# Multi-layer transformer forward pass with weights streamed through a ring

A Trainium2 kernel in raw Bass, and a series of changes to it. Each change is traced through the code, then its result is given.

The kernel runs one 256-token sequence through several mixer layers (recurrent-style, banded, memory, sliding-window and forget-gate attention, and a convolution) and six feed-forward blocks. SP streams the weights as 260 numbered slots into the three places of `raw`; for each slot ACT copies a high part into `w_hi` and the vector engine subtracts to get `w_lo`, and PE forms each product from three matmuls over high and low parts. The counters `raw_landed`, `hi_done`, `lo_done` and `w_used` carry a slot from DMA to ACT to the vector engine to PE and free its place for reuse. Each feed-forward block has 11 steps of gate, up and down slots, with the steps after the first in `Fori` loops; ACT and the vector engine keep the last step of the final block outside the loop, because there are no further slots to split ahead.

## The inputs

The reference program's inputs, by name, type and shape:

~~~text
x: float32 [1, 256, 1024]
mem: float32 [1, 256, 1024]
norm_mix_g: float32 [2, 1024]
norm_ffn_g: float32 [2, 1024]
a_w_in: float32 [1, 1024, 3336]
a_gate_b: float32 [1, 8]
a_conv_w: float32 [1, 4, 1536]
a_conv_b: float32 [1, 1536]
a_head_g: float32 [1, 768]
a_w_out: float32 [1, 1024, 1024]
kv_norm_g: float32 [1024]
w_kv: float32 [1024, 1536]
b_w_in: float32 [1, 1024, 1024]
b_rel_bias: float32 [1, 12, 192]
b_w_out: float32 [1, 1024, 1024]
mem_w_kv: float32 [2, 1024, 512]
ffn_w_up: float32 [2, 1024, 5632]
ffn_conv_w: float32 [2, 3, 2816]
ffn_conv_b: float32 [2, 2816]
ffn_w_down: float32 [2, 2816, 1024]
final_g: float32 [1024]
norm_g_2: float32 [2, 6, 1024]
ffn_w_gate_2: float32 [2, 2, 1024, 2816]
ffn_w_up_2: float32 [2, 2, 1024, 2816]
ffn_w_down_2: float32 [2, 2, 2816, 1024]
ab_w_in_2: float32 [1, 1024, 1792]
conv_w_2: float32 [1, 31, 512]
conv_b_2: float32 [1, 512]
conv_ln_g_2: float32 [1, 512]
conv_ln_b_2: float32 [1, 512]
swa_sinks_2: float32 [1, 8]
ab_w_out_2: float32 [1, 1024, 1024]
fox_w_in_2: float32 [1, 1024, 3088]
fox_b_f_2: float32 [1, 16]
fox_w_out_2: float32 [1, 1024, 1024]
~~~

## The kernel

This version passes the check below. Parts that the changes do not touch are left out, as marked.

~~~python
from contextlib import ExitStack
import concourse.bass as bass
from concourse import mybir
F32 = mybir.dt.float32
F32R = mybir.dt.float32r
BF16 = mybir.dt.bfloat16
ALU = mybir.AluOpType
ACT = mybir.ActivationFunctionType
AXX = mybir.AxisListType.X
P = 128
D = 1024
NCH = D // P
SEQ = 256
NTB = SEQ // P
COLS = 256
RING = 3
SLOTW = NCH * COLS
EPS = 1e-6
DFF = 2816
STEPS = DFF // COLS
FCH = DFF // P
A_WIDTH = 768
A_HEADS = 4
A_DH = A_WIDTH // A_HEADS
A_CONV = 4
ACH = A_WIDTH // P
VA = A_DH + 1
DH = 64
B_HEADS = 12
REL = 192
MAX_REL = 128
CHUNK = 64
MEM_HEADS = 4
MCH = 2
CONV_K = 31
CCH = 4
SWA_HQ = 8
FOX_H = 16
WINDOW = 128
NEG = -1e30
CAUSAL = 3 * P
T_MEM = 0
T_AQK = T_MEM + 4
T_AV = T_AQK + 6
T_AO = T_AV + 3
T_AQM = T_AO + 3
T_AOUT = T_AQM + 1
T_FF0 = T_AOUT + 4
FFN_SLOTS = 3 * STEPS
T_KV = T_FF0 + FFN_SLOTS
T_BIN = T_KV + 6
T_BOUT = T_BIN + 4
T_FF1 = T_BOUT + 4
T_FF2 = T_FF1 + FFN_SLOTS
T_AB = T_FF2 + FFN_SLOTS
T_ABOUT = T_AB + 7
T_FF3 = T_ABOUT + 4
T_FF4 = T_FF3 + FFN_SLOTS
T_FOX = T_FF4 + FFN_SLOTS
T_FOXOUT = T_FOX + 12
T_FF5 = T_FOXOUT + 4
SLOTS = T_FF5 + FFN_SLOTS
FFN_AT = [T_FF0, T_FF1, T_FF2, T_FF3, T_FF4, T_FF5]
PARAM_TILES = 5
C_MIX, C_FFN, C_KV, C_FINAL, C_ACW, C_ACB, C_AHG = 0, 16, 32, 40, 48, 96, 108
C_NG2, C_LNG, C_LNB = 128, 224, 228
C_FCW = [256, 384]
C_FCB = [256 + 66, 384 + 66]
C_CW, C_CB = 512, 636
def a_head_rows(h):
    at, left, out = h * A_DH, A_DH, []
    while left:
        n = min(left, P - at % P)
        out.append((at // P, at % P, n))
        at, left = at + n, left - n
    return out
def softmax_heads():
    return {
        "a_mem": [("mem0", h, 6 + h // 2) for h in range(MEM_HEADS)],
        "band": [("band", h, h // 2) for h in range(B_HEADS)] + [("mem1", h, 6 + h // 2) for h in range(MEM_HEADS)],
        "swa": [("swa", h, 4 + h // 2) for h in range(SWA_HQ)],
        "fox": [("fox", h, h // 2) for h in range(FOX_H)],
    }
HEADS = softmax_heads()
HEAD0 = {"a_mem": 0, "band": 4, "swa": 20, "fox": 28}
def build(nc, x, mem, norm_mix_g, norm_ffn_g, a_w_in, a_gate_b, a_conv_w, a_conv_b, a_head_g, a_w_out,
# ... lines 87 to 91 left out
    with ctx:
        def sb(name, shape, dt=F32):
            return ctx.enter_context(nc.sbuf_tensor(name, shape, dt))
        def sem(name):
            return ctx.enter_context(nc.semaphore(name))
# ... lines 97 to 101 left out
        act_lo = sb("act_lo", [P, NCH, SEQ], F32R)
        nrm = sb("nrm", [P, NCH, SEQ])
        rstd = sb("rstd", [P, SEQ])
        gate_acc = sb("gate_acc", [P, 2, SEQ])
        gate_act = sb("gate_act", [P, 2, SEQ])
        hid = sb("hid", [P, 2, SEQ])
        hid_hi = sb("hid_hi", [P, 2, SEQ], F32R)
# ... lines 109 to 132 left out
        nsink8 = sb("nsink8", [P, SWA_HQ])
        gw = sb("gw", [P, NCH, FOX_H])
        gw_hi = sb("gw_hi", [P, NCH, FOX_H], F32R)
        gw_lo = sb("gw_lo", [P, NCH, FOX_H], F32R)
# ... lines 137 to 147 left out
        tab_dram = nc.dram_tensor("tab_dram", [B_HEADS, 512], F32, kind="Internal").ap()
        oT = aux[:, 0:ACH * SEQ].rearrange("p (c t) -> p c t", c=ACH)
        hm = aux[:, ACH * SEQ:ACH * SEQ + NTB * A_WIDTH].rearrange("p (b f) -> p b f", b=NTB)
        relb = aux[:, :].rearrange("p (h k) -> p h k", h=B_HEADS)
        PADW = CONV_K - 1 + SEQ
# ... lines 153 to 159 left out
        acc = [ctx.enter_context(nc.psum_tensor(f"acc{j}", [P, 512], F32)) for j in range(4)]
        pj = [ctx.enter_context(nc.psum_tensor(f"pj{j}", [P, 512], F32)) for j in range(RING)]
        st = ctx.enter_context(nc.psum_tensor("st", [P, 512], F32))
        raw_landed = [sem(f"raw_landed{r}") for r in range(RING)]
        hi_done = sem("hi_done")
        lo_done = sem("lo_done")
        w_used = sem("w_used")
# ... lines 167 to 170 left out
        small_in = sem("small_in")
        gw_in = sem("gw_in")
        consts = sem("consts")
        vec_const = sem("vec_const")
# ... lines 175 to 254 left out
        def cols(c0, c=0, n=1):
            return par[:, c0 + c:c0 + c + n]
# ... lines 257 to 262 left out
                counts[who] += 1
                evac_of[t] = (who, counts[who])
        def evacuated(eng, t):
            who, n = evac_of[t]
            eng.wait_ge(evac_act if who == "A" else evac_dve, n)
        def up_view(w):
            return w.rearrange("(c p) n -> p c n", p=P)
        @block.sync
        def _(sp):
            def load(base, src, i=0):
                r = base % RING
                if base >= RING:
                    if not isinstance(i, int):
                        sp.wait_ge(hi_done, base - RING)
                    sp.wait_ge(lo_done, base + RING * i - RING + 1)
                dst = raw[:, r, :].rearrange("p (c n) -> p c n", c=src.shape[1])
                sp.dma_start(dst, src).then_inc(raw_landed[r], 16)
            def project(first, w, starts):
                v = up_view(w)
                for j, n0 in enumerate(starts):
                    load(first + j, v[:, :, n0:n0 + COLS])
            def ffn(t0, w_gate, g0, w_up, u0, w_down):
                gv, uv = up_view(w_gate), up_view(w_up)
                dv = w_down.rearrange("(s c p) n -> s p c n", c=2, p=P)
                load(t0, gv[:, :, g0:g0 + COLS])
                load(t0 + 1, uv[:, :, u0:u0 + COLS])
                with sp.Fori(1, STEPS) as i:
                    load(t0 - 1, gv[:, :, bass.ds(i * COLS + g0, COLS)], i)
                    load(t0, uv[:, :, bass.ds(i * COLS + u0, COLS)], i)
                    load(t0 + 1, w_down[bass.ds((i - 1) * COLS, COLS), :].rearrange("(c p) n -> p c n", p=P), i)
                load(t0 + RING * STEPS - 1, dv[STEPS - 1])
            def even(n, start=0, step=COLS):
                return [start + step * j for j in range(n)]
            sp.dma_start(qk[:, 0:8, :].rearrange("p (b c) t -> p b (c t)", b=NTB),
                         mem[0].rearrange("(b p) d -> p b d", p=P)).then_inc(tokens_in[0], 16)
            project(T_MEM, mem_w_kv[0], even(2))
            load(T_MEM + 2, up_view(mem_w_kv[1])[:, :, 0:COLS])
            sp.dma_start(qk[:, 8:16, :].rearrange("p (b c) t -> p b (c t)", b=NTB),
                         x[0].rearrange("(b p) d -> p b d", p=P)).then_inc(tokens_in[1], 16)
            load(T_MEM + 3, up_view(mem_w_kv[1])[:, :, COLS:2 * COLS])
            sp.dma_start(gw[:, :, 0:8], up_view(a_w_in[0])[:, :, 3072:3080]).then_inc(gw_in, 16)
            project(T_AQK, a_w_in[0], even(6 + 3 + 3) + [4 * A_WIDTH + 2 * A_HEADS])
            sp.wait_ge(tabr_ready, 1)
            sp.dma_start(tab_dram, tabr[:, :]).then_inc(tab_out, 16)
            project(T_AOUT, a_w_out[0], even(4))
            ffn(T_FF0, ffn_w_up[0], DFF, ffn_w_up[0], 0, ffn_w_down[0])
            sp.wait_ge(x_ready, 2 * NCH)
            sp.wait_ge(tab_out, 16)
            sp.dma_start(relb[:, :, 0:P],
                         bass.AP(tensor=tab_dram.tensor, offset=P, ap=[[1, P], [512, B_HEADS], [1, P]])).then_inc(relb_in, 16)
            sp.dma_start(relb[:, :, P:CAUSAL],
                         bass.AP(tensor=tab_dram.tensor, offset=0, ap=[[1, P], [512, B_HEADS], [1, 2 * P]])).then_inc(relb_in, 16)
            sp.dma_start(gw[:, :, :], up_view(fox_w_in_2[0])[:, :, 3072:3088]).then_inc(gw_in, 16)
            project(T_KV, w_kv, even(6))
            project(T_BIN, b_w_in[0], even(4))
            project(T_BOUT, b_w_out[0], even(4))
            ffn(T_FF1, ffn_w_up[1], DFF, ffn_w_up[1], 0, ffn_w_down[1])
            ffn(T_FF2, ffn_w_gate_2[0, 0], 0, ffn_w_up_2[0, 0], 0, ffn_w_down_2[0, 0])
            project(T_AB, ab_w_in_2[0], [512, 768, 0, 256, 1024, 1280, 1536])
            load(T_ABOUT, up_view(ab_w_out_2[0])[:, :, 0:COLS])
            load(T_ABOUT + 1, up_view(ab_w_out_2[0])[:, :, COLS:2 * COLS])
            sp.wait_ge(k_ready, 1)
            sp.dma_start(kswap[0:64, :], qk[64:128, 4, :]).then_inc(kswap_in, 16)
            sp.dma_start(kswap[64:128, :], qk[0:64, 4, :]).then_inc(kswap_in, 16)
            load(T_ABOUT + 2, up_view(ab_w_out_2[0])[:, :, 2 * COLS:3 * COLS])
            load(T_ABOUT + 3, up_view(ab_w_out_2[0])[:, :, 3 * COLS:4 * COLS])
            ffn(T_FF3, ffn_w_gate_2[0, 1], 0, ffn_w_up_2[0, 1], 0, ffn_w_down_2[0, 1])
            ffn(T_FF4, ffn_w_gate_2[1, 0], 0, ffn_w_up_2[1, 0], 0, ffn_w_down_2[1, 0])
# ... lines 331 to 333 left out
            for b in range(NTB):
                sp.wait_ge(out_sb, 2 * (b + 1))
                sp.dma_start(out[0, b * P:(b + 1) * P, :],
                             qk[:, 4 * b:4 * b + 4, :].rearrange("p c t -> p (c t)")).then_inc(stored, 16)
            sp.wait_ge(stored, 16 * NTB)
        @block.gpsimd
        def _(pool):
# ... lines 341 to 356 left out
            nc.gpsimd.memset(cum[:, :, :], 0.0)
            nc.gpsimd.memset(vaug[:, :, :, A_DH:VA], 1.0)
            nc.gpsimd.iota(dist[:, 0:P], [[-1, P]], base=0, channel_multiplier=1, allow_small_or_imprecise_dtypes=True)
            nc.gpsimd.iota(dist[:, P:CAUSAL], [[-1, 2 * P]], base=P, channel_multiplier=1,
                           allow_small_or_imprecise_dtypes=True).then_inc(consts, 1)
            pool.wait_ge(consts, 3)
            for src, tile, at, n in rows:
                dims = "abc"[:len(src.shape) - 1]
                v = src.rearrange(f"{' '.join(dims)} (r q) -> ({' '.join(dims)} r) q".replace("()", ""), q=P) if dims else \
                    src.rearrange("(r q) -> r q", q=P)
                pool.dma_start(prow[at:at + n, tile, :], v).then_inc(params_in, 16)
            def spread(vec, n):
                return bass.AP(tensor=vec.tensor, offset=vec.offset, ap=[[0, P], [1, n]])
            pool.dma_start(gate_b[:, :], spread(a_gate_b, 8)).then_inc(small_in, 16)
            pool.dma_start(fox_b[:, :], spread(fox_b_f_2, FOX_H)).then_inc(small_in, 16)
            pool.dma_start(sink[:, :], spread(swa_sinks_2, SWA_HQ)).then_inc(small_in, 16)
            pool.dma_start(tab[:, :], b_rel_bias[0]).then_inc(small_in, 16)
            nc.gpsimd.affine_select(out=ident[:, :], in_=ident[:, :], compare_op=ALU.not_equal, fill=1.0,
                                    base=0, pattern=[[-1, P]], channel_multiplier=1).then_inc(consts, 1)
            nc.gpsimd.affine_select(out=turn8[:, :], in_=turn8[:, :], compare_op=ALU.not_equal, fill=DH ** 0.5,
                                    base=1 - P, pattern=[[1, P]], channel_multiplier=1).then_inc(consts, 1)
            nc.gpsimd.affine_select(out=tri[:, 0:P], in_=tri[:, 0:P], compare_op=ALU.is_ge, fill=0.0,
                                    base=0, pattern=[[1, P]], channel_multiplier=-1).then_inc(consts, 1)
            nc.gpsimd.affine_select(out=sel[:, :, :], in_=sel[:, :, :], compare_op=ALU.not_equal, fill=1.0,
                                    base=0, pattern=[[-1, FOX_H], [0, P]], channel_multiplier=1).then_inc(consts, 1)
            nc.gpsimd.affine_select(out=causal[:, :].rearrange("p (a k) -> p a k", a=3)[:, 0:3:2, :],
                                    in_=causal[:, :].rearrange("p (a k) -> p a k", a=3)[:, 0:3:2, :],
                                    compare_op=ALU.is_ge, fill=NEG, base=0, pattern=[[0, 2], [-1, P]],
                                    channel_multiplier=1).then_inc(consts, 1)
            dv = dist[:, :].rearrange("p (a k) -> p a k", a=3)[:, 0:3:2, :]
# ... lines 387 to 390 left out
            for h in range(A_HEADS):
                pool.wait_ge(ml_e, h + 1)
                ev = s_sb[:, h % 2, 0:CAUSAL].rearrange("p (a k) -> p a k", a=3)[:, 0:3:2, :]
                nc.gpsimd.affine_select(out=ev, in_=ev, compare_op=ALU.is_ge, fill=0.0, base=0,
                                        pattern=[[0, 2], [1, P]], channel_multiplier=-1).then_inc(ml_mask, 1)
            pool.wait_ge(relb_in, 32)
            for half in (0, 2):
                v = relb[CHUNK:P, :, half * P + CHUNK:(half + 1) * P]
                ins = nc.gpsimd.memset(v, NEG)
            ins.then_inc(vec_const, 1)
            pool.wait_ge(x_ready, 4 * NCH)
            nc.gpsimd.memset(apad[:, :, 0:CONV_K - 1], 0.0).then_inc(vec_const, 1)
        @block.scalar
        def _(act):
            def split_hi(base, i=0):
                if isinstance(i, int) and base + RING * i >= SLOTS:
                    return
                r = base % RING
                act.wait_ge(raw_landed[r], 16 * (base // RING + i) + 16)
                if base >= RING:
                    act.wait_ge(w_used, base + RING * i - RING + 1)
                nc.scalar.copy(w_hi[:, r, :], raw[:, r, :]).then_inc(hi_done, 1)
            def deviation(n):
                act.wait_ge(stat, n + 1)
                nc.scalar.activation(rstd[:, :], st[:, 0:SEQ], ACT.Sqrt, bias=eps[:, :]).then_inc(std_done, 1)
            def squares(n, u):
                for c in range(NCH):
                    act.wait_ge(x_ready, NCH * u + c + 1)
                    nc.scalar.activation(nrm[:, c, :], xT[:, c, :], ACT.Square).then_inc(sq_done, 1)
                deviation(n)
            def post_squares(n, t_last):
                act.wait_ge(w_used, t_last + 1)
                for j in range(4):
                    nc.scalar.activation(nrm[:, 2 * j:2 * j + 2, :], acc[j][:, :], ACT.Square).then_inc(sq_done, 2)
                deviation(n)
            def apply_hi(a):
                for c in range(NCH):
                    act.wait_ge(xn_done, NCH * a + c + 1)
                    nc.scalar.copy(act_hi[:, c, :], nrm[:, c, :]).then_inc(act_hi_done, 1)
            def ffn(f, conv):
                t0 = FFN_AT[f]
                def gate(t, s, i=0):
                    split_hi(t + 2, i)
                    bank = pj[t % RING]
                    act.wait_ge(w_used, t + RING * i + 1)
                    if conv:
                        act.wait_ge(ff_act, STEPS * f + s) if f or not isinstance(s, int) else act.wait_ge(qk_act, ACH)
                        for j in range(2):
                            w2 = par[:, bass.ds(C_FCW[f] + 2 * FCH + 2 * s + j, 1)]
                            bb = par[:, bass.ds(C_FCB[f] + 2 * s + j, 1)]
                            nc.scalar.activation(gate_acc[:, j, :], bank[:, j * SEQ:(j + 1) * SEQ], ACT.Identity,
                                                 bias=bb, scale=w2).then_inc(ff_gate, 1)
                        act.wait_ge(ff_conv, STEPS * f + s + 1)
                    if f or not isinstance(s, int):
                        act.wait_ge(ff_hid, STEPS * f + s)
                    src = gate_acc[:, :, :] if conv else bank[:, :].rearrange("p (j t) -> p j t", j=2)
                    nc.scalar.activation(gate_act[:, :, :], src, ACT.Silu).then_inc(ff_act, 1)
                def up_hi(s):
                    act.wait_ge(ff_hid, STEPS * f + s + 1)
                    nc.scalar.copy(hid_hi[:, :, :], hid[:, :, :]).then_inc(ff_hi, 1)
                gate(t0, 0)
                split_hi(t0 + 3)
                up_hi(0)
                def one(i):
                    gate(t0 - 1, i, i)
                    split_hi(t0 + 2, i)
                    split_hi(t0 + 3, i)
                    act.wait_ge(w_used, t0 + 2 + RING * i)
                    up_hi(i)
                alone = t0 + FFN_SLOTS == SLOTS
                with act.Fori(1, STEPS - alone) as i:
                    one(i)
                if alone:
                    one(STEPS - 1)
                split_hi(t0 + RING * STEPS + 1)
            def projection(first, n, take=None):
                for t in range(first, first + n):
                    split_hi(t + 2)
                    if take:
                        act.wait_ge(w_used, t + 1)
                        take(t, t - first)
            def exps(phase, n):
                kind, h, _ = HEADS[phase][n]
                g = HEAD0[phase] + n
                src = pj[g % 2] if kind[:3] in ("mem", "ban") else s_sb[:, g % 2, :]
                act.wait_ge(h_max, g + 1)
# ... lines 477 to 485 left out
            def pt_copy(phase, n):
                kind, h, _ = HEADS[phase][n]
                g = HEAD0[phase] + n
                width = 512 if kind.startswith("mem") else CAUSAL
                act.wait_ge(h_pt, g + 1)
                if g >= 2:
                    act.wait_ge(h_o, g - 1)
                nc.scalar.copy(pt_sb[:, g % 2, 0:width], acc[g % 2][:, 0:width]).then_inc(h_ptc, 1)
            def o_hi(phase, n):
                g = HEAD0[phase] + n
                if n % 2 == 1:
                    c = HEADS[phase][n][2]
                    act.wait_ge(h_o, g + 1)
                    nc.scalar.copy(act_hi[:, c, :], acc[2 + g // 2 % 2][:, 0:SEQ]).then_inc(h_ohi, 1)
            def attention(phase):
                heads = len(HEADS[phase])
                for n in range(heads + 3):
                    if n < heads:
                        exps(phase, n)
                    if 1 <= n <= heads:
                        pt_copy(phase, n - 1)
                    if 2 <= n < heads + 2:
                        o_hi(phase, n - 2)
            def log_sigmoid(n, k):
                act.wait_ge(gates_z, n)
                nc.scalar.activation(lf_sb[:, :, 0:k], za_sb[:, :, 0:k], ACT.Exp, scale=-1.0).then_inc(gates_e, 1)
                act.wait_ge(gates_e, 2 * n - 1)
                nc.scalar.activation(za_sb[:, :, 0:k], lf_sb[:, :, 0:k], ACT.Ln, bias=1.0).then_inc(gates_e, 1)
# ... lines 514 to 518 left out
            projection(T_MEM, 4)
            act.wait_ge(gw_in, 16)
            nc.scalar.copy(gw_hi[:, :, 0:8], gw[:, :, 0:8]).then_inc(gw_split, 1)
            squares(0, 0)
            act.wait_ge(w_used, T_MEM + 4)
# ... lines 524 to 533 left out
            def take_o(t, j):
                nc.scalar.activation(oT[:, 2 * j:2 * j + 2, :], pj[t % RING][:, :], ACT.Sigmoid).then_inc(evac_act, 1)
            projection(T_AQK, 6, take_qk)
            projection(T_AV, 3)
            projection(T_AO, 3, take_o)
            projection(T_AQM, 1)
            log_sigmoid(1, 4)
            act.wait_ge(gates_mm, 1)
            nc.scalar.activation(emm[:, :, :], emm[:, :, :], ACT.Exp, scale=-1.0).then_inc(gates_em, 1)
            for h in range(A_HEADS):
                act.wait_ge(ml_x, h + 1)
                nc.scalar.activation(s_sb[:, h % 2, 0:CAUSAL], p_sb[:, h % 2, 0:CAUSAL], ACT.Exp).then_inc(ml_e, 1)
            for h in range(A_HEADS):
                act.wait_ge(ml_h, h + 1)
                for b in range(NTB):
                    ins = nc.scalar.activation(nrm[:, 2 * h + b, 0:A_DH], hm[:, b, h * A_DH:(h + 1) * A_DH], ACT.Square,
                                               accum_out=small[:, 0, 2 * h + b:2 * h + b + 1])
                ins.then_inc(ml_ss, 1)
            act.wait_ge(ml_ss, A_HEADS)
            nc.scalar.activation(small[:, 1, :], small[:, 0, :], ACT.Sqrt, bias=eps[:, :], scale=1.0 / A_DH).then_inc(ml_std, 1)
            for c in range(ACH):
                act.wait_ge(ml_y, c + 1)
                nc.scalar.copy(act_hi[:, c, :], nrm[:, c, :]).then_inc(ml_yhi, 1)
            attention("a_mem")
            projection(T_AOUT, 4)
            squares(1, 1)
            apply_hi(1)
            ffn(0, True)
# ... lines 562 to 575 left out
            ffn(2, False)
            post_squares(6, T_FF2 + FFN_SLOTS - 1)
            squares(7, 6)
            apply_hi(6)
            def take_gate(t, j):
                nc.scalar.activation(csg[:, 2 * j:2 * j + 2, :], pj[t % RING][:, :], ACT.Sigmoid).then_inc(evac_act, 1)
                if j == 1:
                    pass
# ... lines 584 to 587 left out
            for c in range(CCH):
                nc.scalar.activation(nrm[:, c, :], cv[:, c, :], ACT.Square).then_inc(cv_sq, 1)
            act.wait_ge(cv_var, 1)
            nc.scalar.activation(rstd[:, :], st[:, SEQ:2 * SEQ], ACT.Sqrt, bias=eps[:, :]).then_inc(cv_std, 1)
            for c in range(CCH):
                act.wait_ge(cv_z, 1)
                nc.scalar.activation(nrm[:, c, :], cv[:, c, :], ACT.Silu, bias=cols(C_LNB, c),
                                     scale=cols(C_LNG, c)).then_inc(cv_silu, 1)
                act.wait_ge(cv_silu, c + 1)
                nc.scalar.copy(act_hi[:, c, :], nrm[:, c, :]).then_inc(cv_hi, 1)
            projection(T_ABOUT, 4)
            post_squares(8, T_ABOUT + 3)
            squares(9, 7)
            apply_hi(7)
            ffn(3, False)
            post_squares(10, T_FF3 + FFN_SLOTS - 1)
            squares(11, 8)
            apply_hi(8)
            ffn(4, False)
            post_squares(12, T_FF4 + FFN_SLOTS - 1)
            squares(13, 9)
            apply_hi(9)
            act.wait_ge(gw_in, 32)
            nc.scalar.copy(gw_hi[:, :, :], gw[:, :, :]).then_inc(gw_split, 1)
            projection(T_FOX, 12)
            log_sigmoid(2, FOX_H)
# ... lines 614 to 618 left out
            ffn(5, False)
            post_squares(16, T_FF5 + FFN_SLOTS - 1)
            for b in range(NTB):
                for q in range(2):
                    act.wait_ge(out_t, 2 * b + q + 1)
                    nc.scalar.copy(qk[:, 4 * b + 2 * q:4 * b + 2 * q + 2, :], acc[2 * b + q][:, :]).then_inc(out_sb, 1)
        @block.vector
        def _(dve):
            chain = [0]
            def step(ins):
                chain[0] += 1
                ins.then_inc(dve_step, 1)
                dve.wait_ge(dve_step, chain[0])
            def split_lo(base, i=0):
                if isinstance(i, int) and base + RING * i >= SLOTS:
                    return
                r = base % RING
                dve.wait_ge(hi_done, base + RING * i + 1)
                nc.vector.tensor_tensor(w_lo[:, r, :], raw[:, r, :], w_hi[:, r, :], ALU.subtract).then_inc(lo_done, 1)
            def deviation(n):
                dve.wait_ge(std_done, n + 1)
                step(nc.vector.reciprocal(rstd[:, :], rstd[:, :]))
            def apply(a, col):
                for c in range(NCH + 1):
                    if c < NCH:
                        nc.vector.scalar_tensor_tensor(out=nrm[:, c, :], in0=xT[:, c, :], scalar=cols(col, c),
                                                       in1=rstd[:, :], op0=ALU.mult, op1=ALU.mult).then_inc(xn_done, 1)
                    if c >= 1:
                        dve.wait_ge(act_hi_done, NCH * a + c)
                        nc.vector.tensor_tensor(act_lo[:, c - 1, :], nrm[:, c - 1, :], act_hi[:, c - 1, :],
                                                ALU.subtract).then_inc(act_lo_done, 1)
            def residual(t_last):
                dve.wait_ge(w_used, t_last + 1)
                for j in range(4):
                    xs = xT[:, 2 * j:2 * j + 2, :].rearrange("p c t -> p (c t)")
                    nc.vector.tensor_tensor(xs, acc[j][:, :], xs, ALU.add).then_inc(x_ready, 2)
            def post(n, t_last, col, factor):
                deviation(n)
                for c in range(NCH):
                    ins = nc.vector.scalar_tensor_tensor(
                        out=nrm[:, c, :], in0=acc[c // 2][:, c % 2 * SEQ:(c % 2 + 1) * SEQ], scalar=cols(col, c),
                        in1=rstd[:, :], op0=ALU.mult, op1=ALU.mult)
                    if c % 2:
                        step(ins)
                        xs = xT[:, c - 1:c + 1, :]
                        nc.vector.scalar_tensor_tensor(out=xs, in0=nrm[:, c - 1:c + 1, :], scalar=factor, in1=xs,
                                                       op0=ALU.mult, op1=ALU.add).then_inc(x_ready, 2)
            def ffn(f, conv):
                t0 = FFN_AT[f]
                def gate(t, s, i=0):
                    split_lo(t + 2, i)
                    if conv:
                        bank = pj[t % RING]
                        dve.wait_ge(ff_gate, 2 * STEPS * f + 2 * s + 2)
                        for back in (1, 2):
                            if back == 2:
                                dve.wait_ge(ff_tap, STEPS * f + s + 1)
                            for j in range(2):
                                wt = par[:, bass.ds(C_FCW[f] + (2 - back) * FCH + 2 * s + j, 1)]
                                ins = nc.vector.scalar_tensor_tensor(
                                    out=gate_acc[:, j, back:SEQ], in0=bank[:, j * SEQ:(j + 1) * SEQ - back], scalar=wt,
                                    in1=gate_acc[:, j, back:SEQ], op0=ALU.mult, op1=ALU.add)
                            ins.then_inc(ff_tap if back == 1 else ff_conv, 1)
                def up(t, s, i=0):
                    if f or not isinstance(s, int):
                        dve.wait_ge(ff_lo, STEPS * f + s)
                    dve.wait_ge(ff_act, STEPS * f + s + 1)
                    dve.wait_ge(w_used, t + RING * i + 1)
                    nc.vector.tensor_tensor(hid[:, :, :], gate_act[:, :, :],
                                            pj[t % RING][:, :].rearrange("p (j t) -> p j t", j=2), ALU.mult).then_inc(ff_hid, 1)
                def hid_part(s):
                    dve.wait_ge(ff_hi, STEPS * f + s + 1)
                    nc.vector.tensor_tensor(hid_lo[:, :, :], hid[:, :, :], hid_hi[:, :, :], ALU.subtract).then_inc(ff_lo, 1)
                gate(t0, 0)
                split_lo(t0 + 3)
                up(t0 + 1, 0)
                hid_part(0)
                def one(i):
                    gate(t0 - 1, i, i)
                    split_lo(t0 + 2, i)
                    up(t0, i, i)
                    split_lo(t0 + 3, i)
                    hid_part(i)
                alone = t0 + FFN_SLOTS == SLOTS
                with dve.Fori(1, STEPS - alone) as i:
                    one(i)
                if alone:
                    one(STEPS - 1)
                split_lo(t0 + RING * STEPS + 1)
            def projection(first, n, take=None):
                for t in range(first, first + n):
                    split_lo(t + 2)
                    if take:
                        dve.wait_ge(w_used, t + 1)
                        take(t, t - first)
            def copy_out(dst):
                def take(t, j):
                    nc.vector.tensor_copy(dst(j), pj[t % RING][:, :].rearrange("p (a n) -> p a n", a=2)).then_inc(evac_dve, 1)
                return take
            def scores(phase, n):
# ... lines 719 to 760 left out
            def o_lo(phase, n):
                g = HEAD0[phase] + n
                if n % 2 == 1:
                    c = HEADS[phase][n][2]
                    dve.wait_ge(h_ohi, (g + 1) // 2)
                    nc.vector.tensor_tensor(act_lo[:, c, :], acc[2 + g // 2 % 2][:, 0:SEQ], act_hi[:, c, :],
                                            ALU.subtract).then_inc(h_olo, 1)
# ... lines 768 to 808 left out
            def take_mem(t, j):
                dst = mv[:, j // 2, :, :] if j % 2 else mk[:, j // 2, :, :]
                nc.vector.tensor_copy(dst, pj[t % RING][:, :].rearrange("p (a n) -> p a n", a=2)).then_inc(evac_dve, 1)
            projection(T_MEM, 4, take_mem)
            dve.wait_ge(gw_split, 1)
            nc.vector.tensor_tensor(gw_lo[:, :, 0:8], gw[:, :, 0:8], gw_hi[:, :, 0:8], ALU.subtract).then_inc(gw_split, 1)
            dve.wait_ge(par_ready, 1)
            deviation(0)
# ... lines 817 to 830 left out
            def take_v(t, j):
                at, left = j * COLS, COLS
                while left:
                    h, e = at // A_DH, at % A_DH
                    n = min(left, A_DH - e)
                    off = at - j * COLS
                    ins = nc.vector.tensor_copy(vaug[:, :, h, e:e + n],
                                                pj[t % RING][:, :].rearrange("p (a n) -> p a n", a=2)[:, :, off:off + n])
                    at, left = at + n, left - n
                ins.then_inc(evac_dve, 1)
# ... lines 841 to 859 left out
            def decays(h):
                dve.wait_ge(ml_bc, h + 1)
                if h >= 2:
                    dve.wait_ge(ml_e, h - 1)
                bc = pj[h % 2]
                nc.vector.tensor_scalar(p_sb[:, h % 2, 0:SEQ], bc[:, 0:SEQ], a_tok[:, 0, h:h + 1], 0.0, ALU.add, ALU.min)
                nc.vector.tensor_scalar(p_sb[:, h % 2, SEQ:CAUSAL], bc[:, P:SEQ], a_tok[:, 1, h:h + 1], 0.0, ALU.add,
                                        ALU.min).then_inc(ml_x, 1)
            def weigh(h):
                dve.wait_ge(ml_mask, h + 1)
                dve.wait_ge(ml_s, h + 1)
                if h >= 2:
                    dve.wait_ge(ml_num, h - 1)
                nc.vector.scalar_tensor_tensor(out=pt_sb[:, h % 2, 0:CAUSAL], in0=acc[h % 2][:, 0:CAUSAL], scalar=A_DH ** -0.5,
                                               in1=s_sb[:, h % 2, 0:CAUSAL], op0=ALU.mult, op1=ALU.mult).then_inc(ml_p, 1)
            def divide(h):
                dve.wait_ge(ml_num, h + 1)
                num = acc[2 + h % 2][:, 0:2 * VA].rearrange("p (b e) -> p b e", b=2)
                den = small[:, 1, 2 * h:2 * h + 2]
                ps = num[:, :, A_DH:VA].rearrange("p b e -> p (b e)")
                step(nc.vector.scalar_tensor_tensor(out=den, in0=ps, scalar=-1.0, in1=emm[:, :, h:h + 1].rearrange("p b e -> p (b e)"),
                                                    op0=ALU.mult, op1=ALU.max))
                step(nc.vector.tensor_tensor(den, ps, den, ALU.max))
                step(nc.vector.reciprocal(den, den))
                for b in range(NTB):
                    ins = nc.vector.tensor_scalar(hm[:, b, h * A_DH:(h + 1) * A_DH], num[:, b, 0:A_DH], den[:, b:b + 1], None,
                                                  ALU.mult)
                ins.then_inc(ml_h, 1)
# ... lines 888 to 898 left out
            for h in range(A_HEADS):
                for b in range(NTB):
                    hs = hm[:, b, h * A_DH:(h + 1) * A_DH]
                    ins = nc.vector.tensor_scalar(hs, hs, small[:, 1, 2 * h + b:2 * h + b + 1], None, ALU.mult)
            ins.then_inc(ml_hn, 1)
            for c in range(ACH + 1):
                if c < ACH:
                    dve.wait_ge(ml_t, c + 1)
                    if c == 0:
                        dve.wait_ge(evac_act, 3)
                    nc.vector.scalar_tensor_tensor(out=nrm[:, c, :], in0=pj[c % 2][:, 0:SEQ], scalar=cols(C_AHG, c),
                                                   in1=oT[:, c, :], op0=ALU.mult, op1=ALU.mult).then_inc(ml_y, 1)
                if c >= 1:
                    dve.wait_ge(ml_yhi, c)
                    nc.vector.tensor_tensor(act_lo[:, c - 1, :], nrm[:, c - 1, :], act_hi[:, c - 1, :],
                                            ALU.subtract).then_inc(ml_ylo, 1)
            attention("a_mem")
# ... lines 916 to 919 left out
            ffn(0, True)
            residual(T_FF0 + FFN_SLOTS - 1)
            deviation(2)
            apply(2, C_KV)
# ... lines 924 to 945 left out
            def take_u(t, j):
                if j == 0:
                    dve.wait_ge(evac_act, 5)
                nc.vector.tensor_tensor(apad[:, 2 * j:2 * j + 2, CONV_K - 1:], pj[t % RING][:, :].rearrange("p (a n) -> p a n", a=2),
                                        csg[:, 2 * j:2 * j + 2, :], ALU.mult).then_inc(evac_dve, 1)
            def take_kv(t, j):
                nc.vector.tensor_copy(qk[:, 4, :], pj[t % RING][:, 0:SEQ]).then_inc(k_ready, 1)
                nc.vector.tensor_copy(vtok[:, :, 0:P], pj[t % RING][:, SEQ:].rearrange("p (a n) -> p a n", a=2)).then_inc(evac_dve, 1)
# ... lines 954 to 959 left out
            def tap(c, j):
                src = apad[:, c, j:j + SEQ]
                if j == 0:
                    nc.vector.tensor_scalar(cv[:, c, :], src, cols(C_CW, c), cols(C_CB, c), ALU.mult, ALU.add).then_inc(cv_y, 1)
                else:
                    dve.wait_ge(cv_y, CCH * (j - 1) + c + 1)
                    nc.vector.scalar_tensor_tensor(out=cv[:, c, :], in0=src, scalar=cols(C_CW, 4 * j + c), in1=cv[:, c, :],
                                                   op0=ALU.mult, op1=ALU.add).then_inc(cv_y, 1)
            def some_taps(n):
                for _ in range(2):
                    if taps:
                        tap(*taps.pop(0))
# ... lines 972 to 984 left out
            for c in range(CCH):
                dve.wait_ge(cv_hi, c + 1)
                nc.vector.tensor_tensor(act_lo[:, c, :], nrm[:, c, :], act_hi[:, c, :], ALU.subtract).then_inc(cv_lo, 1)
            projection(T_ABOUT, 4)
            post(8, T_ABOUT + 3, C_NG2 + 24, 1.0)
# ... lines 990 to 999 left out
            dve.wait_ge(gw_split, 3)
            nc.vector.tensor_tensor(gw_lo[:, :, :], gw[:, :, :], gw_hi[:, :, :], ALU.subtract).then_inc(gw_split, 1)
            projection(T_FOX, 8, copy_out(lambda j: qk[:, 2 * j:2 * j + 2, :]))
            projection(T_FOX + 8, 4, copy_out(lambda j: vtok[:, :, j * COLS:(j + 1) * COLS]))
# ... lines 1004 to 1017 left out
        def _(pe):
            def three(dst, w, a, start, stop):
                nc.tensor.matmul(dst, w[0], a[0], start=start, stop=False, skip_group_check=True)
                nc.tensor.matmul(dst, w[0], a[1], start=False, stop=False, skip_group_check=True)
                return nc.tensor.matmul(dst, w[1], a[0], start=False, stop=stop, skip_group_check=True)
            def weights(base, lo, n=P):
                r = base % RING
                return w_hi[:, r, lo:lo + n], w_lo[:, r, lo:lo + n]
            def acts(k, lo=0, n=SEQ):
                return act_hi[:, k, lo:lo + n], act_lo[:, k, lo:lo + n]
            def slot_ready(base, i=0):
                pe.wait_ge(lo_done, base + RING * i + 1)
            def feature_major(base, bank, i=0, first_use=None, widths=2):
# ... lines 1031 to 1037 left out
                return ins
            def token_major(base, bank, i=0, first_use=None, lo=0, n=COLS, at=0, ready=True):
                if ready:
                    slot_ready(base, i)
# ... lines 1042 to 1048 left out
            def down(base, i=0):
                slot_ready(base, i)
                for k in range(2):
                    for c in range(NCH):
                        ins = three(acc[c // 2][:, c % 2 * SEQ:(c % 2 + 1) * SEQ], weights(base, k * D + c * P),
                                    (hid_hi[:, k, :], hid_lo[:, k, :]), start=False, stop=False)
                ins.then_inc(w_used, 1)
            def statistics(n, w=mean_w):
                for c in range(NCH):
                    pe.wait_ge(sq_done, NCH * n + c + 1)
                    ins = nc.tensor.matmul(st[:, 0:SEQ], w[:, :], nrm[:, c, :], start=c == 0, stop=c == NCH - 1)
                ins.then_inc(stat, 1)
            def applied(a):
                return lambda k: pe.wait_ge(act_lo_done, NCH * a + k + 1)
            def ffn(f, a, u):
# ... lines 1064 to 1069 left out
                with pe.Fori(1, STEPS) as i:
                    pe.wait_ge(ff_act, STEPS * f + i)
                    feature_major(t0 - 1, pj[(t0 - 1) % RING], i).then_inc(w_used, 1)
                    pe.wait_ge(ff_hid, STEPS * f + i)
                    feature_major(t0, pj[t0 % RING], i).then_inc(w_used, 1)
                    pe.wait_ge(ff_lo, STEPS * f + i)
                    down(t0 + 1, i)
                pe.wait_ge(ff_lo, STEPS * (f + 1))
                down(t0 + RING * STEPS - 1)
            def project(first, n, form, first_use=None):
                for t in range(first, first + n):
                    if t - RING in evac_of:
                        evacuated(pe, t - RING)
                    form(t, pj[t % RING], first_use=first_use if t == first else None).then_inc(w_used, 1)
            def project_out(first):
                for j in range(4):
                    feature_major(first + j, acc[j]).then_inc(w_used, 1)
# ... lines 1087 to 1096 left out
            def head_v(kind, h, b):
                if kind.startswith("mem"):
                    return mv[:, int(kind[3]), b, h * DH:(h + 1) * DH]
                if kind == "swa":
                    h = h // 4
                return vtok[:, b, h * DH:(h + 1) * DH]
# ... lines 1103 to 1158 left out
            def narrow(width):
                for b in range(NTB):
                    for k in range(NCH):
                        ins = three(st[:, b * width:(b + 1) * width], acts(k, b * P, P),
                                    (gw_hi[:, k, 0:width], gw_lo[:, k, 0:width]), start=k == 0, stop=k == NCH - 1)
                ins.then_inc(gates_ps, 1)
            def cumulate(n, k):
                pe.wait_ge(gates_lf, n)
                nc.tensor.matmul(st[:, 64:64 + k], tri[:, 0:P], lf_sb[:, 0, 0:k], start=True, stop=True)
                nc.tensor.matmul(st[:, 64 + k:64 + 2 * k], tri[:, P:2 * P], lf_sb[:, 0, 0:k], start=True, stop=False)
                nc.tensor.matmul(st[:, 64 + k:64 + 2 * k], tri[:, 0:P], lf_sb[:, 1, 0:k], start=False, stop=True).then_inc(gates_c, 1)
# ... lines 1170 to 1215 left out
            def spread(h):
                if h >= 2:
                    pe.wait_ge(ml_x, h - 1)
                nc.tensor.matmul(pj[h % 2][:, 0:SEQ], sel[0:A_HEADS, h, :], rowc[0:A_HEADS, :], start=True, stop=True).then_inc(ml_bc, 1)
# ... lines 1220 to 1272 left out
            def keys_values(base, bank, first_use=None):
                feature_major(base, bank, widths=1)
                return token_major(base, bank, lo=P, n=P, at=SEQ, ready=False)
# ... lines 1276 to 1321 left out
INPUTS = ["x", "mem", "norm_mix_g", "norm_ffn_g", "a_w_in", "a_gate_b", "a_conv_w", "a_conv_b", "a_head_g", "a_w_out",
# ... lines 1323 to 1325 left out
def kernel(**inputs):
# ... lines 1327 to 1331 left out
    for name in INPUTS:
        a = np.ascontiguousarray(inputs[name])
        arrays[f"in_{name}"] = a
        args.append(nc.dram_tensor(f"in_{name}", a.shape, mybir.dt.from_np(a.dtype), kind="ExternalInput").ap())
    args.append(nc.dram_tensor("out_x", (1, SEQ, D), F32, kind="ExternalOutput").ap())
# ... lines 1337 to 1340 left out
~~~

## The check

Each version is built for the chip and then run in the instruction-level simulator with its race detector on. The run must end, and the outputs must be finite and agree with the reference within bounds. A version can fail by a data race (a PSUM bank conflict among them), a semaphore race, a deadlock, NaN or inf, wrong values, a read of memory that it has not written, or a refusal by the build. The simulator fills memory that was never written with NaN and refuses most reads of bytes that still belong to an earlier tile.

## Change 1, to the kernel above

~~~diff
--- before.py
+++ after.py
@@ -272,8 +272,6 @@
             def load(base, src, i=0):
                 r = base % RING
                 if base >= RING:
-                    if not isinstance(i, int):
-                        sp.wait_ge(hi_done, base - RING)
                     sp.wait_ge(lo_done, base + RING * i - RING + 1)
                 dst = raw[:, r, :].rearrange("p (c n) -> p c n", c=src.shape[1])
                 sp.dma_start(dst, src).then_inc(raw_landed[r], 16)
@@ -403,7 +401,7 @@
         @block.scalar
         def _(act):
             def split_hi(base, i=0):
-                if isinstance(i, int) and base + RING * i >= SLOTS:
+                if base >= SLOTS:
                     return
                 r = base % RING
                 act.wait_ge(raw_landed[r], 16 * (base // RING + i) + 16)
@@ -451,17 +449,12 @@
                 gate(t0, 0)
                 split_hi(t0 + 3)
                 up_hi(0)
-                def one(i):
+                with act.Fori(1, STEPS) as i:
                     gate(t0 - 1, i, i)
                     split_hi(t0 + 2, i)
                     split_hi(t0 + 3, i)
                     act.wait_ge(w_used, t0 + 2 + RING * i)
                     up_hi(i)
-                alone = t0 + FFN_SLOTS == SLOTS
-                with act.Fori(1, STEPS - alone) as i:
-                    one(i)
-                if alone:
-                    one(STEPS - 1)
                 split_hi(t0 + RING * STEPS + 1)
             def projection(first, n, take=None):
                 for t in range(first, first + n):
@@ -630,7 +623,7 @@
                 ins.then_inc(dve_step, 1)
                 dve.wait_ge(dve_step, chain[0])
             def split_lo(base, i=0):
-                if isinstance(i, int) and base + RING * i >= SLOTS:
+                if base >= SLOTS:
                     return
                 r = base % RING
                 dve.wait_ge(hi_done, base + RING * i + 1)
@@ -693,17 +686,12 @@
                 split_lo(t0 + 3)
                 up(t0 + 1, 0)
                 hid_part(0)
-                def one(i):
+                with dve.Fori(1, STEPS) as i:
                     gate(t0 - 1, i, i)
                     split_lo(t0 + 2, i)
                     up(t0, i, i)
                     split_lo(t0 + 3, i)
                     hid_part(i)
-                alone = t0 + FFN_SLOTS == SLOTS
-                with dve.Fori(1, STEPS - alone) as i:
-                    one(i)
-                if alone:
-                    one(STEPS - 1)
                 split_lo(t0 + RING * STEPS + 1)
             def projection(first, n, take=None):
                 for t in range(first, first + n):
~~~

The change drops `load`'s in-loop `hi_done` wait, reduces the `split_hi` and `split_lo` guards to `base >= SLOTS`, and runs every `ffn` step after the first inside `Fori` on both engines. Two things are to be checked: whether `lo_done` alone shows that both readers of a `raw` slot have finished, and whether every slot split on the last trip of `ffn(5)` has a load.

A load of slot s = `base + RING * i` waits `lo_done` at s - 2. The vector engine splits slots in order, so that count comes from slot s - 3, the previous user of the same place of `raw`. That `split_lo` had waited `hi_done` at s - 2, which `split_hi` of slot s - 3 supplies. Both readers lie behind `lo_done`, so the dropped wait costs nothing.

In `ffn(5)` `t0` is 227. On trip 10 ACT calls `split_hi(t0 + 3, i)`: `base >= SLOTS` compares 230 with 260 and goes on, though the slot is 260. The wait on `raw_landed[2]` is 16 * (76 + 10) + 16 = 1392. The last load is slot 259; place 2 receives slots 2 to 257, 86 loads, 1376.

ACT therefore stops before `up_hi(i)`. The vector engine stops in `split_lo(t0 + 3, i)`, needing `hi_done` 261 of 260, before `hid_part(i)`. `ff_lo` stays at 65, PE waits for 66, and SP waits on `out_sb`, which ACT's final copies supply. No load remains that could raise `raw_landed[2]`.

Verdict: it deadlocks.

Result: the version deadlocked.

~~~text
DeadlockException: Deadlock detected!
simulate(): machine quiescent with 7 timeline(s) still parked — deadlock:
  The program has branches, so an instruction said to be still to come may never run.
  Core 0: ACT is stuck at I-2004 (RegisterAlu, just before kernel.py:410): raw_landed2 (Sem102) is 1376 and must be >= 1392. Everything found on this core that adds to it has run; SP I-425 (DMACopy, kernel.py:277) is the last in program order.
  Core 0: PE is stuck at I-10235 (EventSemaphore, just before kernel.py:1008): ff_lo (Sem132) is 65 and must be >= 66. DVE I-4108 (TensorTensor, kernel.py:684) adds 1 on each pass of its loop, and DVE is stuck in that loop at I-4106.
[cut]
~~~

## Change 2, to the kernel above

~~~diff
--- before.py
+++ after.py
@@ -272,8 +272,6 @@
             def load(base, src, i=0):
                 r = base % RING
                 if base >= RING:
-                    if not isinstance(i, int):
-                        sp.wait_ge(hi_done, base - RING)
                     sp.wait_ge(lo_done, base + RING * i - RING + 1)
                 dst = raw[:, r, :].rearrange("p (c n) -> p c n", c=src.shape[1])
                 sp.dma_start(dst, src).then_inc(raw_landed[r], 16)
@@ -693,17 +691,12 @@
                 split_lo(t0 + 3)
                 up(t0 + 1, 0)
                 hid_part(0)
-                def one(i):
+                with dve.Fori(1, STEPS) as i:
                     gate(t0 - 1, i, i)
                     split_lo(t0 + 2, i)
                     up(t0, i, i)
                     split_lo(t0 + 3, i)
                     hid_part(i)
-                alone = t0 + FFN_SLOTS == SLOTS
-                with dve.Fori(1, STEPS - alone) as i:
-                    one(i)
-                if alone:
-                    one(STEPS - 1)
                 split_lo(t0 + RING * STEPS + 1)
             def projection(first, n, take=None):
                 for t in range(first, first + n):
~~~

The change drops `load`'s in-loop `hi_done` wait and makes the vector engine's `ffn` run all remaining steps in `Fori`, while the scalar engine keeps its separate last step. Two things are to be checked: whether each `hi_done` count that `split_lo` awaits in `ffn(5)` is produced by `split_hi`, and whether `lo_done` alone orders a `raw` reload after the scalar engine's read.

In `ffn(5)` `t0` is 227. ACT leaves its loop after trip 9 and calls `one(STEPS - 1)` with the integer 10, so `split_hi(t0 + 3, i)` sees 230 + 30 = 260 = `SLOTS` and returns. ACT has then split slots 0 to 259, and `hi_done` ends at 260. On the vector engine trip 10 is now inside `dve.Fori(1, STEPS)`, where `i` is no integer. The guard `isinstance(i, int) and base + RING * i >= SLOTS` is false, and `split_lo(t0 + 3, i)` waits `hi_done` at 261.

The vector engine stops there, before `hid_part(i)`. `ff_lo` has 5 * 11 + 10 = 65, and PE waits for 66 ahead of the last `down`, slot 259. `w_used` stays at 259, so ACT waits in `post_squares` for 260, and SP waits on `out_sb`, which ACT would raise afterwards. No engine can add the missing `hi_done`.

The dropped wait plays no part: a load of slot s waits `lo_done` at s - 2, and `split_lo` of slot s - 3 had itself waited for `split_hi` of that slot.

Verdict: it deadlocks.

Result: the version deadlocked.

~~~text
DeadlockException: Deadlock detected!
simulate(): machine quiescent with 7 timeline(s) still parked — deadlock:
  The program has branches, so an instruction said to be still to come may never run.
  Core 0: DVE is stuck at I-4118 (TensorTensor, kernel.py:635): hi_done (Sem103) is 260 and must be >= 261. Everything found on this core that adds to it has run; ACT I-2024 (TensorCopy, kernel.py:410) is the last in program order.
  Core 0: PL is stuck at I-10346 (EventSemaphore, just after kernel.py:400): barrier_Pool_Activation_PE_DVE_SP_gather (Sem96) is 0 and must be >= 4. SP I-10343 (Drain, just after kernel.py:334) would add 1, but comes 3 instructions after I-445, where SP is stuck; 3 more instructions would add to it.
[cut]
~~~

## Change 3, to the kernel above

~~~diff
--- before.py
+++ after.py
@@ -272,8 +272,6 @@
             def load(base, src, i=0):
                 r = base % RING
                 if base >= RING:
-                    if not isinstance(i, int):
-                        sp.wait_ge(hi_done, base - RING)
                     sp.wait_ge(lo_done, base + RING * i - RING + 1)
                 dst = raw[:, r, :].rearrange("p (c n) -> p c n", c=src.shape[1])
                 sp.dma_start(dst, src).then_inc(raw_landed[r], 16)
@@ -300,7 +298,6 @@
             sp.dma_start(qk[:, 8:16, :].rearrange("p (b c) t -> p b (c t)", b=NTB),
                          x[0].rearrange("(b p) d -> p b d", p=P)).then_inc(tokens_in[1], 16)
             load(T_MEM + 3, up_view(mem_w_kv[1])[:, :, COLS:2 * COLS])
-            sp.dma_start(gw[:, :, 0:8], up_view(a_w_in[0])[:, :, 3072:3080]).then_inc(gw_in, 16)
             project(T_AQK, a_w_in[0], even(6 + 3 + 3) + [4 * A_WIDTH + 2 * A_HEADS])
             sp.wait_ge(tabr_ready, 1)
             sp.dma_start(tab_dram, tabr[:, :]).then_inc(tab_out, 16)
@@ -371,6 +368,7 @@
             pool.dma_start(fox_b[:, :], spread(fox_b_f_2, FOX_H)).then_inc(small_in, 16)
             pool.dma_start(sink[:, :], spread(swa_sinks_2, SWA_HQ)).then_inc(small_in, 16)
             pool.dma_start(tab[:, :], b_rel_bias[0]).then_inc(small_in, 16)
+            pool.dma_start(gw[:, :, 0:8], up_view(a_w_in[0])[:, :, 3072:3080]).then_inc(gw_in, 16)
             nc.gpsimd.affine_select(out=ident[:, :], in_=ident[:, :], compare_op=ALU.not_equal, fill=1.0,
                                     base=0, pattern=[[-1, P]], channel_multiplier=1).then_inc(consts, 1)
             nc.gpsimd.affine_select(out=turn8[:, :], in_=turn8[:, :], compare_op=ALU.not_equal, fill=DH ** 0.5,
@@ -403,7 +401,7 @@
         @block.scalar
         def _(act):
             def split_hi(base, i=0):
-                if isinstance(i, int) and base + RING * i >= SLOTS:
+                if base >= SLOTS:
                     return
                 r = base % RING
                 act.wait_ge(raw_landed[r], 16 * (base // RING + i) + 16)
@@ -451,17 +449,12 @@
                 gate(t0, 0)
                 split_hi(t0 + 3)
                 up_hi(0)
-                def one(i):
+                with act.Fori(1, STEPS) as i:
                     gate(t0 - 1, i, i)
                     split_hi(t0 + 2, i)
                     split_hi(t0 + 3, i)
                     act.wait_ge(w_used, t0 + 2 + RING * i)
                     up_hi(i)
-                alone = t0 + FFN_SLOTS == SLOTS
-                with act.Fori(1, STEPS - alone) as i:
-                    one(i)
-                if alone:
-                    one(STEPS - 1)
                 split_hi(t0 + RING * STEPS + 1)
             def projection(first, n, take=None):
                 for t in range(first, first + n):
@@ -546,7 +539,7 @@
             for h in range(A_HEADS):
                 act.wait_ge(ml_h, h + 1)
                 for b in range(NTB):
-                    ins = nc.scalar.activation(nrm[:, 2 * h + b, 0:A_DH], hm[:, b, h * A_DH:(h + 1) * A_DH], ACT.Square,
+                    ins = nc.scalar.activation(gate_act[:, b, 0:A_DH], hm[:, b, h * A_DH:(h + 1) * A_DH], ACT.Square,
                                                accum_out=small[:, 0, 2 * h + b:2 * h + b + 1])
                 ins.then_inc(ml_ss, 1)
             act.wait_ge(ml_ss, A_HEADS)
@@ -630,7 +623,7 @@
                 ins.then_inc(dve_step, 1)
                 dve.wait_ge(dve_step, chain[0])
             def split_lo(base, i=0):
-                if isinstance(i, int) and base + RING * i >= SLOTS:
+                if base >= SLOTS:
                     return
                 r = base % RING
                 dve.wait_ge(hi_done, base + RING * i + 1)
@@ -693,17 +686,12 @@
                 split_lo(t0 + 3)
                 up(t0 + 1, 0)
                 hid_part(0)
-                def one(i):
+                with dve.Fori(1, STEPS) as i:
                     gate(t0 - 1, i, i)
                     split_lo(t0 + 2, i)
                     up(t0, i, i)
                     split_lo(t0 + 3, i)
                     hid_part(i)
-                alone = t0 + FFN_SLOTS == SLOTS
-                with dve.Fori(1, STEPS - alone) as i:
-                    one(i)
-                if alone:
-                    one(STEPS - 1)
                 split_lo(t0 + RING * STEPS + 1)
             def projection(first, n, take=None):
                 for t in range(first, first + n):
~~~

The change drops `load`'s `hi_done` wait, simplifies the split guards, unpeels both `ffn` loops, issues the first `gw` load from `pool`, and squares heads into `gate_act`. Two things are to be checked: whether every `raw_landed` count that `split_hi` awaits in `ffn(5)` is reached, and whether successive heads may overwrite `gate_act` with only the existing ordering.

In `ffn(5)` `t0` is 227, and trip 10 of `act.Fori(1, STEPS)` calls `split_hi(t0 + 3, i)`. Base 230 passes the guard `base >= SLOTS`, so slot 260 is awaited: `raw_landed[2]` at 16 * (76 + 10) + 16 = 1392. Place 2 receives slots 2 to 257, 86 loads, 1376. That wait has no source, but it lies in the last feed-forward.

In the first mixer ACT already writes `gate_act[:, b, 0:A_DH]` for four heads. Head 1 with b = 0 covers the 192 columns of head 0 with b = 0; `nrm[:, 2 * h + b, 0:A_DH]` had given eight separate places. Between the two writes stands `act.wait_ge(ml_h, h + 1)`, a count of the vector engine's `divide`. Only the b = 1 square of each head raises `ml_ss`, which ACT awaits after the loop. The Trainium skill (ScalarE: Activation LUTs) says back-to-back ACTIVATEs overlap, so issue order shows no completion.

This data race is met first. On a chip it alone would harm nothing: the squares are by-products, and the sums go through `accum_out` to distinct columns of `small`.

Verdict: it fails with a data race.

Result: the version failed with a data race.

~~~text
RaceCondition: Single-core race (core 0)
WRITE(gate_act) without proper synchronization with prior op WRITE(gate_act) which is Activation instruction #70, but this WRITE is only synchronized with Activation instructions through #68.
Prior Instruction I-675 : ACT Activation wait:S[ml_h]>=1 out=[dt.float32@gate_act_set:[[512, 128], [1, 192]], dt.float32@small_set:[[16, 128], [1, 1]]] in=[dt.float32@aux_set+1536:[[4608, 128], [1, 192]], 0, 1, 0] func=ActivationFunctionType.Square 
Current Instruction I-678 : ACT Activation wait:S[ml_h]>=2 out=[dt.float32@gate_act_set:[[512, 128], [1, 192]], dt.float32@small_set+2:[[16, 128], [1, 1]]] in=[dt.float32@aux_set+1728:[[4608, 128], [1, 192]], 0, 1, 0] func=ActivationFunctionType.Square 
~~~

## Change 4, to the kernel above

~~~diff
--- before.py
+++ after.py
@@ -272,8 +272,6 @@
             def load(base, src, i=0):
                 r = base % RING
                 if base >= RING:
-                    if not isinstance(i, int):
-                        sp.wait_ge(hi_done, base - RING)
                     sp.wait_ge(lo_done, base + RING * i - RING + 1)
                 dst = raw[:, r, :].rearrange("p (c n) -> p c n", c=src.shape[1])
                 sp.dma_start(dst, src).then_inc(raw_landed[r], 16)
@@ -286,9 +284,10 @@
                 dv = w_down.rearrange("(s c p) n -> s p c n", c=2, p=P)
                 load(t0, gv[:, :, g0:g0 + COLS])
                 load(t0 + 1, uv[:, :, u0:u0 + COLS])
+                g_rest, u_rest = gv[:, :, g0 + COLS:g0 + DFF], uv[:, :, u0 + COLS:u0 + DFF]
                 with sp.Fori(1, STEPS) as i:
-                    load(t0 - 1, gv[:, :, bass.ds(i * COLS + g0, COLS)], i)
-                    load(t0, uv[:, :, bass.ds(i * COLS + u0, COLS)], i)
+                    load(t0 - 1, g_rest[:, :, bass.ds((i - 1) * COLS, COLS)], i)
+                    load(t0, u_rest[:, :, bass.ds((i - 1) * COLS, COLS)], i)
                     load(t0 + 1, w_down[bass.ds((i - 1) * COLS, COLS), :].rearrange("(c p) n -> p c n", p=P), i)
                 load(t0 + RING * STEPS - 1, dv[STEPS - 1])
             def even(n, start=0, step=COLS):
~~~

The change drops `load`'s in-loop `hi_done` wait and indexes the gate and up weights through the pre-sliced views `g_rest` and `u_rest` at `(i - 1) * COLS`. Two things are to be checked: whether the `lo_done` wait alone orders each `raw` reload after the reads in `split_hi` and `split_lo`, and whether the new views and offsets select the original columns on every trip.

`raw` is read by `nc.scalar.copy(w_hi[:, r, :], raw[:, r, :])` in `split_hi` and by the subtraction in `split_lo`. `split_lo` of slot n waits `hi_done` at n + 1, so the scalar copy of slot n is complete before the subtraction starts and raises `lo_done` to n + 1. A load of slot s waits `lo_done` at s - 2, which is n = s - 3, the slot that held the same place. In `ffn(0)`, `t0` = 21, trip 1 loads slots 23, 24 and 25 and waits for 21, 22 and 23, the splits of slots 20, 21 and 22. Both reads precede each reload, and a removed wait cannot add a block.

`g_rest` starts at column `g0` + 256 and is 2816 - 256 = 2560 wide. At (i - 1) * 256 it selects from `g0` + i * 256, the former start. i = 1 gives `g0` + 256, and i = 10 gives `g0` + 2560, whose 256 columns end exactly at `g0` + `DFF`. `u_rest` does the same from `u0`. Each trip reads its original block, and no slice leaves its view.

Verdict: it passes the check.

Result: the version passed the check.
